# A change to a kernel

A Trainium2 kernel in raw Bass. Each change is traced through the code before it is run; then its result is given, and at the end why.

## The inputs

From the reference program:

~~~python
D_MODEL = 1024
BATCH = 1
SEQ = 512
DEPTH = 2
DEC_BATCH = 1
DEC_SEQ = 32
PAST_LEN = 128
CHUNK = 64
N_PAIRS = DEPTH // 2
EPS = 1e-6
NEG_INF = -1e30
ROPE_THETA = 500000.0
HEAD_DIM = 64
ROT_DIM = HEAD_DIM // 4
Q_BLOCK = 128
POOL_WINDOWS = (2, 4, 8, 16)
POOL_GROUP = D_MODEL // 8
D_A = len(POOL_WINDOWS) * POOL_GROUP
POOL_STATE = max(POOL_WINDOWS) - 1
H_B = D_MODEL // 128
HKV_B = 2
GQA_B = H_B // HKV_B
WINDOW = 128
WIN_CHUNKS = WINDOW // CHUNK
D_B = H_B * HEAD_DIM
D_EVEN_IN = D_A + D_B + 2 * HKV_B * HEAD_DIM
H_C = 4
DK_C = 64
DV_C = 128
GATE_RANK = 16
GATE_NORM = 16.0
D_CQK = H_C * DK_C
D_C = H_C * DV_C
H_D = 4
HD_D = 64
D_D = H_D * 2 * HD_D
D_ODD_IN = 2 * D_CQK + 2 * D_C + GATE_RANK + 3 * D_D
D_FF = 2816
CONV_W = 3
kernel_name = 'hybrid_streaming_encoder_step'
_drawn_inputs = setup_inputs
def setup_inputs(seed: int = 0) -> dict:
    key = jax.random.key(seed)
    ks = iter(list(jax.random.split(key, 32)))
    def nrm(shape, scale):
        return scale * jax.random.normal(next(ks), shape, jnp.float32)
    def gain(shape):
        return 1.0 + 0.05 * jax.random.normal(next(ks), shape, jnp.float32)
    swa_rows = min(WINDOW, PAST_LEN)
    return {
        'x_prompt': nrm((BATCH, SEQ, D_MODEL), 1.0),
        'x_sample': nrm((DEC_BATCH, DEC_SEQ, D_MODEL), 1.0),
        'cache_pool': nrm((N_PAIRS, DEC_BATCH, POOL_STATE, D_A), 1.0),
        'cache_swa_k': nrm((N_PAIRS, DEC_BATCH, swa_rows, HKV_B, HEAD_DIM), 1.0),
        'cache_swa_v': nrm((N_PAIRS, DEC_BATCH, swa_rows, HKV_B, HEAD_DIM), 1.0),
        'state_gla': nrm((N_PAIRS, DEC_BATCH, H_C, DK_C, DV_C), 0.5),
        'cache_diff_k': nrm((N_PAIRS, DEC_BATCH, PAST_LEN, H_D, 2, HD_D), 1.0),
        'cache_diff_v': nrm((N_PAIRS, DEC_BATCH, PAST_LEN, H_D, 2 * HD_D), 1.0),
        'cache_ffn_conv': nrm((DEPTH, DEC_BATCH, CONV_W - 1, D_FF), 1.0),
        'norm_mix_w': gain((DEPTH, D_MODEL)),
        'norm_ffn_w': gain((DEPTH, D_MODEL)),
        'final_norm_w': gain((D_MODEL,)),
        'even_w_in': nrm((N_PAIRS, D_MODEL, D_EVEN_IN), D_MODEL ** -0.5),
        'pool_w': nrm((N_PAIRS, len(POOL_WINDOWS), POOL_GROUP, POOL_GROUP), POOL_GROUP ** -0.5),
        'pool_scale': gain((N_PAIRS, D_A)),
        'swa_sinks': nrm((N_PAIRS, H_B), 1.0),
        'even_w_out': nrm((N_PAIRS, D_A + D_B, D_MODEL), (D_A + D_B) ** -0.5),
        'odd_w_in': nrm((N_PAIRS, D_MODEL, D_ODD_IN), D_MODEL ** -0.5),
        'gla_w_gate2': nrm((N_PAIRS, GATE_RANK, D_CQK), GATE_RANK ** -0.5),
        'gla_b_gate': nrm((N_PAIRS, D_CQK), 0.1),
        'gla_norm_w': gain((N_PAIRS, DV_C)),
        'diff_lambda': nrm((N_PAIRS, 4, HD_D), 0.1),
        'diff_norm_w': gain((N_PAIRS, 2 * HD_D)),
        'odd_w_out': nrm((N_PAIRS, D_C + D_D, D_MODEL), (D_C + D_D) ** -0.5),
        'ffn_w_up': nrm((DEPTH, D_MODEL, 2 * D_FF), D_MODEL ** -0.5),
        'ffn_conv_w': nrm((DEPTH, CONV_W, D_FF), 0.5),
        'ffn_conv_b': nrm((DEPTH, D_FF), 0.02),
        'ffn_w_down': nrm((DEPTH, D_FF, D_MODEL), D_FF ** -0.5),
    }
def setup_inputs(seed=0):
    import zlib
    import numpy as np
    out = dict(_drawn_inputs(seed))
    spreads = {}
    factors = {'swa_sinks': 8.0, 'gla_norm_w': 3.62, 'diff_norm_w': 3.914, 'ffn_conv_b': 3.719}
    for name, (base, spread) in spreads.items():
        noise = np.random.default_rng([zlib.crc32(name.encode()), seed]).standard_normal(out[name].shape)
        drawn = base * np.exp(spread * noise) if base else spread * noise
        out[name] = jnp.asarray(drawn.astype(out[name].dtype))
    for name, factor in factors.items():
        out[name] = (out[name] * factor).astype(out[name].dtype)
    return out
~~~

## The kernel

This version passes the check below. Parts that the changes do not touch are left out, as marked.

~~~python
import math
from contextlib import ExitStack
import concourse.bass as bass
import numpy as np
from concourse import mybir
F32 = mybir.dt.float32
F32R = mybir.dt.float32r
BF16 = mybir.dt.bfloat16
ALU = mybir.AluOpType
ACT = mybir.ActivationFunctionType
AX = mybir.AxisListType
P = 128
# ... lines 13 to 16 left out
KC = D // P
FF = 2816
FC = FF // P
# ... lines 20 to 30 left out
EVEN_IN, ODD_IN, OUT, UP, DOWN_PARTS = 10, 25, 8, 2 * FC, 3
DOWN = KC * DOWN_PARTS
DOWN_ORDER = [(0, 0), (0, 1), (1, 0), (1, 1), (0, 2), (1, 2)]
S_EVEN_OUT = EVEN_IN
S_UP = [EVEN_IN + OUT, 0]
S_DOWN = [S_UP[0] + UP, 0]
S_ODD_IN = S_DOWN[0] + DOWN
S_ODD_OUT = S_ODD_IN + ODD_IN
S_UP[1] = S_ODD_OUT + OUT
# ... lines 40 to 55 left out
X_ODD = 3 * KC
# ... lines 57 to 62 left out
def build(nc, io):
    ctx = ExitStack()
    with ctx:
# ... lines 66 to 83 left out
        y_hi, y_lo = y_both[:, 0], y_both[:, 1]
# ... lines 85 to 192 left out
        in_even, in_odd = sem("in_even"), sem("in_odd")
        in_w = [sem(f"in_w{r}") for r in range(RAW)]
        out_done = sem("out_done")
        ticks = sem("ticks")
        w_hi_done, w_ready, stacked = sem("w_hi_done"), sem("w_ready"), sem("stacked")
        slab_done, mid_done = sem("slab_done"), sem("mid_done")
        sum_ready = sem("sum_ready")
        turned, side_mm = sem("turned"), sem("side_mm")
        s_ready, p_turned, o_ready = sem("s_ready"), sem("p_turned"), sem("o_ready")
        att_ready, og_ready = sem("att_ready"), sem("og_ready")
        head_sum = sem("head_sum")
        act, vec = sem("act"), sem("vec")
        sq_ready, rms_ready, h_hi_done = sem("sq_ready"), sem("rms_ready"), sem("h_hi_done")
        evac = sem("evac")
        silu_in, gated = sem("silu_in"), sem("gated")
        gla_hi, gla_lo = sem("gla_hi"), sem("gla_lo")
        v_out = sem("v_out")
        e_ready, pT_out, y_hi_done = sem("e_ready"), sem("pT_out"), sem("y_hi_done")
        gate_l, decays = sem("gate_l"), sem("decays")
        gelu_ready, ffn_hi = sem("gelu_ready"), sem("ffn_hi")
        gate_out, val_out = sem("gate_out"), sem("val_out")
        hsq_ready, hrms_ready = sem("hsq_ready"), sem("hrms_ready")
        setup = sem("setup")
        sum_add, h_ready = sem("sum_add"), sem("h_ready")
        x_upd, x_low = sem("x_upd"), sem("x_low")
        diff_ready = sem("diff_ready")
        y_lo_done = sem("y_lo_done")
        negm, p_norm = sem("negm"), sem("p_norm")
        gate_z, cum_ready, gla_in = sem("gate_z"), sem("cum_ready"), sem("gla_in")
        att_out, st_ready = sem("att_out"), sem("st_ready")
        head_out = sem("head_out")
        og_read, head_y = sem("og_read"), sem("head_y")
        gate_apart, val_apart = sem("gate_apart"), sem("val_apart")
        edge_in, tap_ready = sem("edge_in"), sem("tap_ready")
        conv_ready, y_f, y_ready = sem("conv_ready"), sem("y_f"), sem("y_ready")
        lam_sum, lam_exp = sem("lam_sum"), sem("lam_exp")
        in_cache = sem("in_cache")
        y_out, y_out_pool = sem("y_out"), sem("y_out_pool")
        last_rstd, x_weighed = sem("last_rstd"), sem("x_weighed")
        x_one, sq_one = sem("x_one"), sem("sq_one")
# ... lines 233 to 240 stand in the diff
            for place in range(2):
                count = ODD_FILL[u][place]
# ... lines 243 to 249 stand in the diff
            if b == 4:
                return (SEQ, SMP), (SEQ, PAST + SMP), [("cache", P), (4, SMP)]
            lo = max(b - 1, 0)
            return (b * P, P), (lo * P, (b + 1 - lo) * P), [(t, P) for t in range(lo, b + 1)]
        def odd_block(b):
            if b == 4:
                return (SEQ, SMP), (SEQ, PAST + SMP), [("cache", P), (4, SMP)]
            return (b * P, P), (0, (b + 1) * P), [(t, P) for t in range(b + 1)]
        def s_even(u):
            b = u % 2
            return psum[:, 2 * b:2 * b + 2, :].rearrange("p c (h k) -> p (c h) k", h=2)
        class Order:
            def __init__(self, eng, own):
                self.eng, self.own, self.n = eng, own, {}
                self.last = None
            def __call__(self, ins, sem_=None):
                s = self.own if sem_ is None else sem_
                ins.then_inc(s, 1)
                self.n[s.name] = self.n.get(s.name, 0) + 1
                self.last = (s, self.n[s.name])
                return self.n[s.name]
            def wait(self):
                self.eng.wait_ge(*self.last)
        def in_acc(first, n):
            return 1 if first and n == 2 else 2 + n % 2
        def settle(eng):
            eng.wait_ge(in_const, 16)
        block = ctx.enter_context(nc.Block())
        @block.sync
        def _(sp):
            def load(s, r):
                sp.dma_start(w_raw[:, r], io["weights"][s]).then_inc(in_w[r], 16)
            load(0, 0)
            for c in range(KC):
                sp.dma_start(x[:, c], io["x"][:, c]).then_inc(in_x[c], 16)
            load(1, 1)
            for s in range(RAW, RING):
                sp.wait_ge(w_ready, s - RAW + 1)
                load(s, s % RAW)
            with sp.Fori(1, NSLAB // RING) as i:
# ... lines 290 to 303 left out
        def _(pool):
            pool.memset(tick[:, :], 0.0).then_inc(ticks, 1)
            def split(i, k, first=False):
                s = RING * i + k
                pool.wait_ge(in_w[k % RAW], (RING // RAW) * 16 * i + 16 * (k // RAW + 1))
                if not first:
                    pool.wait_ge(ticks, 1)
                    pool.wait_ge(slab_done, s - RING + 1)
# ... lines 312 to 346 left out
        def _(pe):
            def tiles(acc, s, pairs, first, last):
                for n, (kt, xh, xl) in enumerate(pairs):
                    wh = w_hi[:, s % RING, kt * P:(kt + 1) * P]
                    wl = w_lo[:, s % RING, kt * P:(kt + 1) * P]
                    for half in range(2):
                        cols = slice(half * HALF, (half + 1) * HALF)
                        out = psum[:, 2 * acc + half, 0:HALF]
                        pe.matmul(out, wh, xh[:, cols], start=first and n == 0, stop=False)
                        pe.matmul(out, wh, xl[:, cols], start=False, stop=False)
                        ins = pe.matmul(out, wl, xh[:, cols], start=False, stop=last and n == len(pairs) - 1)
                return ins
# ... lines 359 to 384 left out
            def in_projection(n_norm, s0, ev0, chunks, side):
                for n in range(chunks):
                    pe.wait_ge(w_ready, s0 + n + 1)
# ... lines 388 to 392 left out
                    for c in range(ahead, KC):
                        if n_norm and n == 0 and c == KC - 2:
                            pe.wait_ge(w_ready, s0 + 2)
                            tiles(in_acc(False, 1), s0 + 1, h_tiles(0, 2), True, False)
                        if n == 0:
                            pe.wait_ge(h_ready, KC * n_norm + c + 1)
                        if n_norm and n == 0:
                            ins = low_rank(in_acc(False, n), s0 + n, c)
                        else:
                            ins = tiles(in_acc(n_norm == 0, n), s0 + n, h_tiles(c, c + 1), c == 0, c == KC - 1)
                        if n_norm == 0 and n == 2 and c == 1:
                            total(n_norm, 0)
                    ins.then_inc(slab_done, 1)
# ... lines 406 to 408 left out
            def out_chunk(s, m, acc, yh, yl, c0):
                pe.wait_ge(w_ready, s + 1)
                part = [(4 * (m % 2) + c, yh[:, c0 + c], yl[:, c0 + c]) for c in range(4)]
                tiles(acc, s, part, True, True).then_inc(slab_done if m % 2 else mid_done, 1)
            def ffn(layer, n_norm, upd0):
                s0, d0, f0 = S_UP[layer], S_DOWN[layer], FC * layer
                def up(i, k, fresh=False):
                    pe.wait_ge(w_ready, RING * i + (s0 + k + 1))
                    if not fresh:
                        pe.wait_ge(val_out if k % 2 else gate_out, 2 * i + (f0 + k // 2 - 1))
                    for c in range(KC):
                        ins = tiles_apart(k, s0 + k, c, h_both[:, :, c], c == 0, c == KC - 1)
                    ins.then_inc(slab_done, 1)
                pe.wait_ge(w_ready, s0 + 2)
                for c in range(KC):
                    pe.wait_ge(h_ready, KC * n_norm + c + 1)
                    for k in range(2):
                        ins = tiles_apart(k, s0 + k, c, h_both[:, :, c], c == 0, c == KC - 1)
                        if c == KC - 1:
                            ins.then_inc(slab_done, 1)
# ... lines 429 to 435 left out
                def down(i, q):
                    for at_, (half, part) in enumerate(DOWN_ORDER):
# ... lines 438 to 440 left out
                        if part == 0:
                            pe.wait_ge(x_upd, 4 * i + (upd0 + j - 1))
# ... lines 443 to 448 left out
                        ins.then_inc(slab_done, 1)
# ... lines 450 to 516 left out
            def out_fill(s_out, m, upd0, ev):
                if m >= 1:
                    pe.wait_ge(x_upd, upd0 + m)
                elif s_out == S_EVEN_OUT:
# ... lines 521 to 523 left out
                out_chunk(s_out + m // 2, m, 3, y_hi, y_lo, 0)
# ... lines 525 to 528 left out
            for u, (b, c) in enumerate(EU):
# ... lines 530 to 537 left out
                if u in EVEN_FILL:
                    out_fill(S_EVEN_OUT, EVEN_FILL[u], 0, EVEN_IN)
# ... lines 540 to 544 left out
            for m in range(len(EVEN_FILL), KC):
                out_fill(S_EVEN_OUT, m, 0, EVEN_IN)
            pe.wait_ge(y_lo_done, 9)
            for m in range(KC):
                pe.wait_ge(x_upd, KC + m - 1)
                out_chunk(S_EVEN_OUT + 4 + m // 2, m, 2 + m % 2, h_hi, h_lo, 4)
# ... lines 551 to 640 left out
            def odd_scores(u):
                b, h = OU[u]
# ... lines 643 to 647 left out
                    pe.wait_ge(in_cache, 32)
                elif u == 1:
                    pe.wait_ge(hrms_ready, 5)
                else:
                    pe.wait_ge(pT_out, 10 + u - 1)
                for c in (1, 0):
                    rows = slice(64 * c, 64 * c + 64)
                    S = psum[0:nq, 2 * (u % 2) + c, 0:nk]
                    ins = pe.matmul(S, d_qT[rows, h, q0:q0 + nq], d_kT[rows, h, k0:k0 + nk],
                                    start=True, stop=b == 4)
                    if b < 4:
                        ins = pe.matmul(psum[0:nq, 2 * (u % 2) + c, nk - CHUNK:nk], mask_q[rows, 0], mask_k[rows],
                                        start=False, stop=True)
                    ins.then_inc(s_ready, 1)
            def odd_values(u):
                b, h = OU[u]
                (_, nq), _, runs = odd_block(b)
                pe.wait_ge(pT_out, 10 + u + 1)
                if h == 0 and b >= 1:
                    pe.wait_ge(head_out, b)
                for kb, (t, kn) in enumerate(runs):
                    v = d_vc[0:kn, h * P:(h + 1) * P] if t == "cache" else o_dv[0:kn, t, h * P:(h + 1) * P]
                    ins = pe.matmul(psum[:, 4, h * nq:(h + 1) * nq], v, d_probsT[u % 2][0:kn, kb * nq:(kb + 1) * nq],
                                    start=kb == 0, stop=kb == len(runs) - 1)
                ins.then_inc(o_ready, 1)
            def odd_head_sums(b):
                nq = TILES[b][1]
                pe.wait_ge(hsq_ready, 5 + b + 1)
                pe.matmul(psum[:, 5, 0:4 * nq], ones, sq_h[:, 0:4 * nq], start=True, stop=True).then_inc(head_sum, 1)
            def gate_fill(e, k0, k1):
                s = S_ODD_IN + ODD_PROJ + e
                if k0 == 0:
                    pe.wait_ge(w_ready, s + 1)
                    pe.wait_ge(evac, EVEN_IN + ODD_PROJ + e if e else EVEN_IN + ODD_PROJ - 1)
                ins = tiles(3, s, h_tiles(k0, k1), k0 == 0, k1 == KC)
                if k1 == KC:
                    ins.then_inc(slab_done, 1)
            def gla_fill(m, c0, c1):
                s = S_ODD_OUT + m // 2
                if c0 == 0:
# ... lines 688 to 699 stand in the diff
                item, k0, k1 = fill_at[u, place]
                if item < 4:
                    gate_fill(item, k0, k1)
                else:
                    gla_fill(item - 4, k0, k1)
            odd_scores(0)
            odd_scores(1)
            odd_fill(-1, 1)
            for u, (b, h) in enumerate(OU):
                (q0, nq), _, runs = odd_block(b)
                pe.wait_ge(p_norm, 20 + u + 1)
                for kb, (_, kn) in enumerate(runs):
                    ins = pe.transpose(psum[0:kn, 2 * (u % 2), kb * nq:(kb + 1) * nq],
                                       d_probs[u % 2][0:nq, 0, kb * P:kb * P + kn], ident[0:nq, 0:nq])
                ins.then_inc(p_turned, 1)
                if u >= 1:
                    odd_values(u - 1)
                odd_fill(u, 0)
                if u + 2 < len(OU):
                    odd_scores(u + 2)
                odd_fill(u, 1)
                if h == 1 and b >= 1:
                    odd_head_sums(b - 1)
            odd_values(19)
            gla_fill(6, 0, 4)
            odd_head_sums(4)
# ... lines 726 to 732 stand in the diff
            pe.matmul(psum[:, 4, 0:ONE], ones, sumsq[:, 0:ONE], start=True, stop=False)
            pe.matmul(psum[:, 5, 0:TWO], ones, sumsq[:, ONE:T], start=True, stop=False)
            pe.wait_ge(sq_one, 1)
            pe.matmul(psum[:, 4, 0:ONE], ones, sq[:, (KC - 1) % 2, 0:ONE], start=False, stop=True).then_inc(sum_ready, 1)
            pe.wait_ge(sq_ready, KC * 5)
            pe.matmul(psum[:, 5, 0:TWO], ones, sq[:, (KC - 1) % 2, ONE:T], start=False, stop=True).then_inc(sum_ready, 1)
        @block.scalar
        def _(ac):
            o = Order(ac, act)
            loop = [None]
            def square(c, n, i=None):
                if i is not None:
                    settle(ac)
                o(ac.activation(sq[:, c % 2], x[:, c] if i is None else x[:, 4 * i + c], ACT.Square), sq_ready)
            def norm_hi(c, n, i=None):
                ch = c if i is None else 4 * i + c
                if i is not None:
                    settle(ac)
                w = norm_w[:, n, c:c + 1] if i is None else norm_w[:, n, bass.ds(ch, 1)]
                ac.activation(h_hi[:, ch], x[:, ch], ACT.Copy, scale=w).then_inc(h_hi_done, 1)
            def rms(n, acc):
                if n:
                    load_tables(EXP_LN_SET)
                ac.wait_ge(sum_ready, n + 1)
                o(ac.activation(halves(rstd), pair(acc), ACT.Ln, bias=eps, scale=1.0 / D))
                o.wait()
                o(ac.activation(rstd[:, :], rstd[:, :], ACT.Exp, scale=-0.5), rms_ready)
            def load_tables(which):
                nc.scalar.add_instruction(mybir.InstLoadActFuncSet(
                    name=nc.get_next_instruction_name(), engine=mybir.EngineType.Activation,
                    act_func_set_id=which, ins=[], outs=[]))
            def dma(dst, src, s):
                ac.dma_start(dst, src).then_inc(s, 16)
            def ffn(layer, n_norm, upd0):
                s0, d0, f0, g0 = S_UP[layer], S_DOWN[layer], FC * layer, sums(n_norm + 1)
                def high(i, p):
                    ac.wait_ge(y_f, 2 * i + (f0 + p))
                    settle(ac)
                    ac.activation(y_hi[:, 2 * i + (p - 1)], sq[:, 1 - p], ACT.Copy).then_inc(ffn_hi, 1)
                def chunk(i, p):
                    f = 2 * i + p
                    one = slice(f, f + 1) if isinstance(i, int) else bass.ds(f, 1)
                    ac.wait_ge(slab_done, 4 * i + (s0 + 2 * p + 1))
# ... lines 776 to 782 left out
                    ac.wait_ge(slab_done, 4 * i + (s0 + 2 * p + 2))
# ... lines 784 to 795 left out
                if n_norm < 3:
                    with ac.Fori(0, 2) as i:
                        for j in range(4):
                            ac.wait_ge(x_upd, 4 * i + (upd0 + j + 1))
# ... lines 800 to 804 left out
                for c in range(KC - 1):
                    ac.wait_ge(x_upd, upd0 + c + 1)
# ... lines 807 to 816 left out
                ac.wait_ge(x_upd, upd0 + c + 1)
# ... lines 818 to 826 left out
            def out_norm(n, upd0, early):
                for m in range(KC):
                    ac.wait_ge(x_upd, upd0 + m + 1)
# ... lines 830 to 848 left out
            def pooled(p, g, acc):
                ac.wait_ge(side_mm, p)
                ac.activation(halves(y_hi[:, g]), pair(acc), ACT.Copy,
# ... lines 852 to 911 left out
            ac.wait_ge(x_upd, 3 * KC)
# ... lines 913 to 923 left out
            for n in range(ODD_PROJ):
# ... lines 925 to 950 left out
                if n >= GLA_SLOT0:
# ... lines 952 to 960 left out
                    elif k >= 2:
# ... lines 962 to 977 left out
            def odd_exp(u):
                b, h = OU[u]
                (_, nq), (_, nk), _ = odd_block(b)
                sm = small[0:nq, u % 2]
                if u >= 2:
                    ac.wait_ge(p_turned, 10 + u - 1)
                ac.wait_ge(negm, 20 + u + 1)
                for c in (1, 0):
                    ac.activation(d_probs[u % 2][0:nq, c, 0:nk], psum[0:nq, 2 * (u % 2) + c, 0:nk],
                                  ACT.Exp, bias=sm[:, 4 + c:5 + c], scale=0.125,
                                  accum_out=sm[:, 8 + c:9 + c]).then_inc(e_ready, 1)
            def odd_turned(u):
                b, h = OU[u]
                (q0, nq), _, runs = odd_block(b)
                ac.wait_ge(p_turned, 10 + u + 1)
                ac.wait_ge(o_ready, 10 + u - 1)
                bank = psum[:, 2 * (u % 2), :]
                if b < 4:
                    n = len(runs) * P
                    ac.activation(d_probsT[u % 2][:, 0:n], bank[:, 0:n], ACT.Copy).then_inc(pT_out, 1)
                else:
                    ac.activation(d_probsT[u % 2][:, 0:nq], bank[:, 0:nq], ACT.Copy)
                    ac.activation(d_probsT[u % 2][0:SMP, nq:2 * nq], bank[0:SMP, nq:2 * nq], ACT.Copy)\
                        .then_inc(pT_out, 1)
            def head_squares(b):
                nq = TILES[b][1]
                ac.wait_ge(head_out, b + 1)
                ac.wait_ge(head_sum, 5 + b)
                ac.activation(sq_h[:, 0:4 * nq], head_t[:, 0:4 * nq], ACT.Square).then_inc(hsq_ready, 1)
            def head_rstd(b):
                nq = TILES[b][1]
                ac.wait_ge(head_sum, 5 + b + 1)
                o(ac.activation(r_h[:, 0:4 * nq], psum[:, 5, 0:4 * nq], ACT.Ln, bias=eps, scale=1.0 / P))
                o.wait()
                ac.activation(r_h[:, 0:4 * nq], r_h[:, 0:4 * nq], ACT.Exp, scale=-0.5).then_inc(hrms_ready, 1)
            def head_hi(b):
                q0, nq = TILES[b]
                ac.wait_ge(head_y, 5 + b + 1)
                ac.activation(d_hi[:, :, q0:q0 + nq], head_t[:, 0:4 * nq].rearrange("p (h q) -> p h q", h=4),
                              ACT.Copy).then_inc(y_hi_done, 1)
            def gate_silu(e):
                ac.wait_ge(evac, EVEN_IN + ODD_PROJ + e + 1)
                ac.activation(g_raw[:, e], g_raw[:, e], ACT.Silu).then_inc(silu_in, 1)
                load_tables(EXP_LN_SET)
            def gate_hi(e):
                ac.wait_ge(gated, e + 1)
                ac.activation(y_hi[:, e], o_og[:, e], ACT.Copy).then_inc(gla_hi, 1)
            odd_exp(0)
# ... lines 1026 to 1043 stand in the diff
            dma(io["state_new"][:, 0], o_st[:, 0], out_done)
            dma(io["state_new"][:, 1], o_s_out[:, :], out_done)
            dma(io["diff_k_new"][:, :, 0:SEQ], d_kT[:, :, 0:SEQ], out_done)
            dma(io["diff_k_new"][:, :, SEQ:T], d_kT[:, :, SEQ + PAST:KEYS], out_done)
            out_norm(3, X_ODD + KC, KC)
            ac.wait_ge(out_done, 16 * 14)
            ffn(1, 3, X_ODD + 2 * KC)
        @block.vector
        def _(ve):
            o = Order(ve, vec)
            def clear_sum(n):
                if n:
                    ve.wait_ge(sum_ready, n)
                o(ve.memset(sumsq[:, :], 0.0))
            def add_square(c, n, i=0):
                ve.wait_ge(sq_ready, 4 * i + (KC * n + c + 1))
                ve.tensor_tensor(sumsq[:, :], sumsq[:, :], sq[:, c % 2], ALU.add).then_inc(sum_add, 1)
            def norm_low(c, n, i=None):
                ch = c if i is None else 4 * i + c
                ve.wait_ge(h_hi_done, KC * n + c + 1 if i is None else 4 * i + (KC * n + c + 1))
                if i is not None:
                    settle(ve)
                w = norm_w[:, n, c:c + 1] if i is None else norm_w[:, n, bass.ds(ch, 1)]
                ve.scalar_tensor_tensor(h_lo[:, ch], x[:, ch], w, h_hi[:, ch].bitcast(F32),
                                        ALU.mult, ALU.subtract).then_inc(h_ready, 1)
            def inverse_rms(n):
                ve.wait_ge(rms_ready, n + 1)
            def grouped(dst, acc, gap):
                for src, c, w in pieces(acc):
                    at_ = c + gap + (gap if c >= SEQ else 0)
                    ins = ve.tensor_tensor(dst[:, at_:at_ + w], src, rstd[:, c:c + w], ALU.mult)
                return ins
# ... lines 1076 to 1084 stand in the diff
                    if m:
                        if m - 1 < early:
                            norm_low(m - 1, n)
                        ve.wait_ge(sum_add, sums(n) + m - 1)
                        add_square(m - 1, n)
                for m in range(min(early, KC - 1), KC):
                    if m == min(early + 2, KC):
                        ve.wait_ge(sum_add, sums(n) + KC - 1)
                        add_square(KC - 1, n)
                    norm_low(m, n)
                if early == KC:
                    ve.wait_ge(sum_add, sums(n) + KC - 1)
                    add_square(KC - 1, n)
            def ffn(layer, n_norm, upd0):
                s0, d0, f0 = S_UP[layer], S_DOWN[layer], FC * layer
                def low(i, p):
                    f = 2 * i + (p - 1)
                    ve.wait_ge(ffn_hi, 2 * i + (f0 + p))
                    settle(ve)
                    ve.tensor_tensor(y_lo[:, f], sq[:, 1 - p], y_hi[:, f].bitcast(F32), ALU.subtract).then_inc(y_ready, 1)
                def fold(acc, rest):
                    two = psum[:, 2 * acc + 1, 0:TWO]
                    ve.tensor_tensor(two, two, rest, ALU.add).then_inc(vec, 1)
                    return two
                def chunk(i, p):
                    f = 2 * i + p
                    one = slice(f, f + 1) if isinstance(i, int) else bass.ds(f, 1)
                    g, c = gate[p], conv[p]
                    def tap(j):
                        return conv_w[:, layer, one, j]
                    ve.wait_ge(slab_done, 4 * i + (s0 + 2 * p + 1))
                    if layer or not (isinstance(i, int) and i == 0):
                        ve.wait_ge(conv_ready, 2 * i + (f0 + p - 1))
                    settle(ve)
                    at_ = 10 * i + (vec0 + 5 * p)
                    ve.tensor_tensor(g[:, 2:2 + ONE], psum[:, 4 * p, 0:ONE], rstd[:, 0:ONE], ALU.mult)
                    ve.wait_ge(gate_apart, 2 * i + (f0 + p + 1))
                    two = fold(2 * p, gate_rest)
                    ve.wait_ge(vec, at_ + 1)
                    ve.tensor_tensor(g[:, 2 + ONE:2 + SEQ], two[:, 0:SEQ - ONE], rstd[:, ONE:SEQ], ALU.mult)
# ... lines 1125 to 1139 left out
                    ve.wait_ge(slab_done, 4 * i + (s0 + 2 * p + 2))
# ... lines 1141 to 1165 left out
                def down(i, j):
                    ve.wait_ge(slab_done, 12 * i + (d0 + 6 * (j // 2) + 4 + j % 2 + 1))
# ... lines 1168 to 1176 left out
                    ve.tensor_tensor(xm[:, ONE:T], xm[:, ONE:T], psum[:, acc + 1, TWO:2 * TWO],
                                     ALU.add).then_inc(x_upd, 1)
# ... lines 1179 to 1245 left out
            def pooled_low(p, g, acc):
                ve.wait_ge(y_hi_done, p)
                o(ve.scalar_tensor_tensor(halves(y_lo[:, g]), pair(acc), const("pool_scale")[:, g:g + 1],
                                          halves(y_hi[:, g]).bitcast(F32), ALU.mult, ALU.subtract), y_lo_done)
            for n in range(EVEN_IN):
                acc = in_acc(True, n)
                ve.wait_ge(slab_done, n + 1)
# ... lines 1253 to 1259 left out
                elif n == 3:
# ... lines 1261 to 1266 left out
                    pooled_low(n - 5, n - 5, (n - 5) % 2)
                if n in (4, 6):
                    pool_windows(n // 2)
            def even_max(u):
                b, c = EU[u]
                (_, nq), (_, nk), _ = even_block(b)
                sm = small[0:nq, u % 2]
                for g in range(2):
                    a, d = 2 * g, 2 * g + 2
                    sink = const("sinks")[0:nq, 4 * g + 2 * c:4 * g + 2 * c + 2]
                    ve.wait_ge(s_ready, 2 * u + g + 1)
                    o(ve.tensor_reduce(sm[:, a:d], s_even(u)[0:nq, a:d, 0:nk], AX.X, ALU.max))
                    o.wait()
                    o(ve.scalar_tensor_tensor(sm[:, a:d], sm[:, a:d], 0.125, sink, ALU.mult, ALU.max))
                    o.wait()
                    o(ve.tensor_scalar(sm[:, 4 + a:4 + d], sm[:, a:d], -1.0, None, ALU.mult))
                    o(ve.tensor_tensor(sm[:, 12 + a:12 + d], sink, sm[:, a:d], ALU.subtract), negm)
            def even_normalise(u):
                b, _ = EU[u]
                (_, nq), (_, nk), _ = even_block(b)
                sm = small[0:nq, u % 2]
                for c in range(2):
                    a, d = 2 * c, 2 * c + 2
                    inv = sm[:, 20 + a:20 + d]
                    ve.wait_ge(e_ready, 2 * u + c + 1)
                    o(ve.tensor_tensor(inv, sm[:, 8 + a:8 + d], sm[:, 16 + a:16 + d], ALU.add))
                    o.wait()
                    o(ve.reciprocal(inv, inv))
                    o.wait()
                    pr = probs[u % 2][0:nq, :].rearrange("p (h k) -> p h k", h=4)[:, a:d, 0:nk]
                    o(ve.tensor_tensor(pr, pr, inv.unsqueeze(2).broadcast_to([nq, 2, nk]), ALU.mult), p_norm)
            def even_low(b):
                (q0, nq), _, _ = even_block(b)
                ve.wait_ge(y_hi_done, 4 + b + 1)
                o(ve.tensor_tensor(h_lo[:, 4:8, q0:q0 + nq], psum[:, 4 + b % 2, 0:4 * nq].rearrange("p (j q) -> p j q", j=4),
                                   h_hi[:, 4:8, q0:q0 + nq].bitcast(F32), ALU.subtract), y_lo_done)
            even_max(0)
            even_max(1)
            pooled_low(4, 0, 3)
            even_normalise(0)
            for u, (b, c) in enumerate(EU):
# ... lines 1308 to 1320 stand in the diff
            out_norm(S_EVEN_OUT, 0, 1, 4)
            ve.wait_ge(out_done, 16 * 7)
            ffn(0, 1, 2 * KC)
            inverse_rms(2)
            ve.wait_ge(in_odd, 16 * NODD)
            lp = o_lp[:, :].rearrange("p (a b d) -> p a b d", a=2, b=2)
            o(ve.tensor_tensor(lp[:, :, 0], lp[:, :, 0], lp[:, :, 1], ALU.mult))
            o.wait()
            o(ve.tensor_reduce(lam[:, 0:2], lp[:, :, 0], AX.X, ALU.add), lam_sum)
            o(ve.tensor_scalar(dnorm[:, :], const("diff_norm"), 1.0 - LAMBDA_INIT, None, ALU.mult))
            ve.wait_ge(lam_exp, 1)
            o(ve.tensor_tensor(lam[:, 4:5], lam[:, 2:3], lam[:, 3:4], ALU.subtract))
            o.wait()
            o(ve.tensor_scalar(lam[:, 5:6], lam[:, 4:5], LAMBDA_INIT, None, ALU.add))
            state_n = [0]
            for n, kind in enumerate(ODD_CHUNKS):
                acc = 2 + n % 2
                src = pair(acc)
                ve.wait_ge(slab_done, S_ODD_IN + n + 1)
                if kind == "cr":
                    o(ve.tensor_tensor(halves(o_cr[0:48, :]), src[0:48], halves(rstd[0:48, :]), ALU.mult), evac)
                elif kind == "cq":
                    o(ve.scalar_tensor_tensor(halves(o_q[:, n - 1]), src, 0.125, halves(rstd), ALU.mult, ALU.mult), evac)
                elif kind == "ck":
                    o(ve.tensor_tensor(halves(o_k[:, n - 3]), src, halves(rstd), ALU.mult), evac)
                elif kind in ("cv", "dv"):
                    if n >= 7:
                        ve.wait_ge(turned, n - 5 if n < 10 else 6 + (n - 11) // 2)
                    o(ve.tensor_tensor(halves(oz[:, n % 2]), src, halves(rstd), ALU.mult), evac)
                if n == 5:
                    scale_rope(o_rope)
                if n == 1:
                    o.wait()
                    o(ve.memset(resets, 1.0))
                    o.wait()
                    o(ve.memset(resets[:, 0:SEQ].rearrange("p (n c) -> p n c", c=CHUNK)[:, :, 0:1], 0.0))
                    o(ve.memset(resets[:, SEQ:SEQ + 1], 0.0))
                    o(ve.memset(o_st[:, 0], 0.0))
                    ve.wait_ge(side_mm, 5)
                    for j in range(2):
                        gt = gate_tmp[j]
# ... lines 1362 to 1435 left out
            def odd_max(u):
                b, h = OU[u]
                (_, nq), (_, nk), _ = odd_block(b)
                sm = small[0:nq, u % 2]
                ve.wait_ge(s_ready, 20 + 2 * u + 2)
                o(ve.tensor_reduce(sm[:, 0:2], psum[0:nq, 2 * (u % 2):2 * (u % 2) + 2, 0:nk], AX.X, ALU.max))
                o.wait()
                o(ve.tensor_scalar(sm[:, 4:6], sm[:, 0:2], -0.125, None, ALU.mult), negm)
            def odd_normalise(u):
                b, h = OU[u]
                (_, nq), (_, nk), _ = odd_block(b)
                sm = small[0:nq, u % 2]
                p0, p1 = d_probs[u % 2][0:nq, 0, 0:nk], d_probs[u % 2][0:nq, 1, 0:nk]
                ve.wait_ge(e_ready, 20 + 2 * u + 2)
                o(ve.reciprocal(sm[:, 20:22], sm[:, 8:10]))
                o.wait()
                o(ve.tensor_scalar(p1, p1, sm[:, 21:22], lam[0:nq, 5:6], ALU.mult, ALU.mult))
                o.wait()
                o(ve.scalar_tensor_tensor(p0, p0, sm[:, 20:21], p1, ALU.mult, ALU.subtract), p_norm)
            def head_copy(b):
                nq = TILES[b][1]
                ve.wait_ge(o_ready, 10 + 4 * b + 4)
                if b:
                    ve.wait_ge(y_lo_done, 9 + b)
                o(ve.tensor_copy(head_t[:, 0:4 * nq], psum[:, 4, 0:4 * nq]), head_out)
            def head_scale(b):
                nq = TILES[b][1]
                ve.wait_ge(hrms_ready, 5 + b + 1)
                o(ve.scalar_tensor_tensor(head_t[:, 0:4 * nq], head_t[:, 0:4 * nq], dnorm[:, :], r_h[:, 0:4 * nq],
                                          ALU.mult, ALU.mult), head_y)
            def head_low(b):
                q0, nq = TILES[b]
                ve.wait_ge(y_hi_done, 9 + b + 1)
                o(ve.tensor_tensor(d_lo[:, :, q0:q0 + nq], head_t[:, 0:4 * nq].rearrange("p (h q) -> p h q", h=4),
                                   d_hi[:, :, q0:q0 + nq].bitcast(F32), ALU.subtract), y_lo_done)
            def gate_in(e):
                ve.wait_ge(slab_done, S_ODD_IN + ODD_PROJ + e + 1)
                o(ve.tensor_tensor(halves(g_raw[:, e]), pair(3), halves(rstd), ALU.mult), evac)
            def gate_mix(e):
                ve.wait_ge(silu_in, e + 1)
                o(ve.tensor_tensor(o_og[:, e], o_og[:, e], g_raw[:, e], ALU.mult), gated)
# ... lines 1477 to 1487 stand in the diff
                    head_copy(b - 1)
                if u + 2 < len(OU):
                    odd_max(u + 2)
                if h == 2 and b >= 1:
# ... lines 1492 to 1511 stand in the diff
            out_norm(S_ODD_OUT, KC, 3, KC)
            ve.wait_ge(out_done, 16 * 14)
            ffn(1, 3, X_ODD + 2 * KC)
            ve.wait_ge(last_rstd, 1)
            for c in VECTOR_LAST:
                ve.scalar_tensor_tensor(halves(x[:, c]), halves(x[:, c]), norm_w[:, 4, c:c + 1], pair(3),
                                        ALU.mult, ALU.mult).then_inc(y_out, 1)
_INS = {"x": (P, KC, T), "weights": (NSLAB, P, 1024), "consts": (P, NCONST), "pool_w": (P, 4, P),
        "swa_v": (P, P), "rope": (P, 2, T), "swa_k": (P, P), "pool_past": (P, 4, PS), "gate_w": (48, 256),
        "lambda": (P, 256), "state": (P, 256), "diff_k": (P, 4, P), "diff_v": (P, 512)}
_OUTS = {"y": (P, KC * T), "pool_new": (P, 4, 2, PS), "swa_v_new": (2, P, P), "swa_k_new": (P, 2, P),
         "state_new": (P, 2, 256), "diff_k_new": (P, 4, T), "diff_v_new": (T, 512), "tails": (P, 2, FC, 4)}
def lay_out(i):
    f = {k: np.asarray(v) for k, v in i.items()}
    out = {}
    tok = np.concatenate([f["x_prompt"][0], f["x_sample"][0]])
    out["x"] = np.ascontiguousarray(tok.T.reshape(KC, P, T).transpose(1, 0, 2))
    w = np.zeros((NSLAB, P, KC, P), np.float32)
    def columns(m):
        return m.reshape(m.shape[0] // P, P, m.shape[1] // P, P).transpose(2, 1, 0, 3)
    e = f["even_w_in"][0]
    q = e[:, 512:1024].reshape(D, 2, 4, 64).transpose(0, 2, 1, 3).reshape(D, 512)
    w[0:EVEN_IN] = columns(np.concatenate([e[:, 128:512], e[:, 1152:1280], e[:, 1024:1152], q, e[:, 0:128]], 1))
    def out_slabs(m, s):
        for half in range(2):
            t = m[512 * half:512 * (half + 1)].reshape(4, P, 4, 2, P)
            w[s + 4 * half:s + 4 * half + 4] = t.transpose(2, 1, 3, 0, 4).reshape(4, P, KC, P)
    eo = f["even_w_out"][0]
    eo = np.concatenate([eo[0:512], eo[512:].reshape(2, 4, 64, D).transpose(1, 0, 2, 3).reshape(512, D)])
    out_slabs(eo, S_EVEN_OUT)
    oi = f["odd_w_in"][0]
    swap = [0, 2, 1, 3]
    heads = lambda m: m.reshape(D, 4, P)[:, swap].reshape(D, 512)
    cr = np.zeros((D, P), np.float32)
    cr[:, 0:16] = cr[:, 32:48] = oi[:, 1536:1552]
    dvk = np.stack([oi[:, 2576:3088].reshape(D, 4, P), oi[:, 2064:2576].reshape(D, 4, P)], 2).reshape(D, 1024)
    w[S_ODD_IN:S_ODD_OUT] = columns(np.concatenate(
        [cr, oi[:, 0:512], heads(oi[:, 512:1024]), dvk, oi[:, 1552:2064], heads(oi[:, 1024:1536])], 1))
    oo = f["odd_w_out"][0]
    out_slabs(np.concatenate([oo[0:512].reshape(4, P, D)[swap].reshape(512, D), oo[512:]]), S_ODD_OUT)
# ... lines 1552 to 1628 left out
~~~

## The check

Each version is built for the chip and then run in the instruction-level simulator with its race detector on. The run must end, and the outputs must be finite and agree with the reference within bounds. A version can fail by a data race, a semaphore race, a deadlock, NaN or inf, wrong values, a read of memory that it has not written, or a refusal by the build. The simulator fills memory that was never written with NaN and refuses most reads of bytes that still belong to an earlier tile. The race detector takes semaphore waits and drains, with what follows from them, as order. Queue order serves between TensorE's matmuls and transposes, except in the row-tile case below; on another engine it does not order a compute instruction's write after an earlier compute instruction's read, whatever the distance. It also counts as data races, when nothing orders them, two engines on one PSUM bank and 32-partition quadrant, reads included; two matmuls from different row tiles of one tiling mode into one bank and quadrant; and two Pool instructions in which different Q7 cores both read or both write the same 16 partitions, the cores being counted from each operand's start partition. A wait on an engine's compute instruction covers its earlier compute instructions. Most reads of SBUF or PSUM bytes last written under another tensor's name are refused, padding included.

## Change 1, to the kernel above

~~~diff
--- before.py
+++ after.py
@@ -233,8 +233,8 @@
         EU = [(b, c) for b in range(5) for c in range(2)]
         OU = [(b, h) for b in range(5) for h in range(4)]
         EVEN_FILL = {0: 0, 1: 1, 2: 2, 4: 3, 6: 4, 8: 5, 9: 6}
-        ODD_FILL = {-1: (0, 8), 0: (1, 2), 1: (1, 2), 2: (1, 1), 3: (1, 3), 4: (1, 3), 5: (1, 3), 6: (1, 3),
-                    7: (1, 1), 8: (0, 1), 9: (0, 1)} | {u: (1, 1) for u in range(10, 20)}
+        ODD_FILL = {-1: (0, 7), 0: (1, 2), 1: (1, 2), 2: (1, 1), 3: (1, 3), 4: (1, 3), 5: (1, 3), 6: (1, 3),
+                    7: (1, 1), 8: (0, 1), 9: (0, 1), 19: (1, 2)} | {u: (1, 1) for u in range(10, 19)}
         FILL_SIZE = [KC] * 4 + [4] * KC
         fill_at, fill_end, done, item = {}, {}, 0, 0
         for u in range(-1, 20):
@@ -243,7 +243,7 @@
                 fill_at[u, place] = (item, done, done + count)
                 done += count
                 if done == FILL_SIZE[item]:
-                    fill_end[u] = item
+                    fill_end[u, place] = item
                     done, item = 0, item + 1
         assert done == 0 and item == 10
         def even_block(b):
@@ -688,12 +688,12 @@
                     pe.wait_ge(w_ready, s + 1)
                     if m == 0:
                         pe.wait_ge(evac, EVEN_IN + ODD_IN)
-                    else:
-                        pe.wait_ge(x_upd, X_ODD + m)
+                    elif m != KC - 2:
+                        pe.wait_ge(x_upd, X_ODD + min(m, KC - 2))
                 for c in range(c0, c1):
                     if m == 0:
                         pe.wait_ge(gla_lo, c + 1)
-                    ins = tiles(3, s, [(4 * (m % 2) + c, y_hi[:, c], y_lo[:, c])], c == 0, c == 3)
+                    ins = tiles(0 if m == KC - 2 else 3, s, [(4 * (m % 2) + c, y_hi[:, c], y_lo[:, c])], c == 0, c == 3)
                 if c1 == 4:
                     ins.then_inc(slab_done if m % 2 else mid_done, 1)
             def odd_fill(u, place):
@@ -726,7 +726,8 @@
             gla_fill(7, 0, 4)
             pe.wait_ge(y_lo_done, 9 + 5)
             for m in range(KC):
-                pe.wait_ge(x_upd, X_ODD + KC + m - 1)
+                if m:
+                    pe.wait_ge(x_upd, X_ODD + KC + m - 1)
                 out_chunk(S_ODD_OUT + 4 + m // 2, m, 2 + m % 2, d_hi, d_lo, 0)
             ffn(1, 3, X_ODD + 2 * KC)
             pe.wait_ge(sum_add, sums(5) - 1)
@@ -1026,18 +1027,18 @@
             odd_exp(1)
             for u, (b, h) in enumerate(OU):
                 odd_turned(u)
-                if fill_end.get(u - 1, 4) < 4:
-                    gate_silu(fill_end[u - 1])
-                if fill_end.get(u - 2, 4) < 4:
-                    gate_hi(fill_end[u - 2])
+                if 1 <= u < len(OU) - 1:
+                    odd_exp(u + 1)
+                if fill_end.get((u, 0), 4) < 4:
+                    gate_silu(fill_end[u, 0])
                 if h == 0 and b >= 1:
                     head_squares(b - 1)
                 if h == 2 and b >= 1:
                     head_rstd(b - 1)
                 if h == 3 and b >= 1:
                     head_hi(b - 1)
-                if u + 2 < len(OU):
-                    odd_exp(u + 2)
+                if fill_end.get((u - 1, 0), 4) < 4:
+                    gate_hi(fill_end[u - 1, 0])
             head_squares(4)
             head_rstd(4)
             head_hi(4)
@@ -1076,9 +1077,8 @@
             def add_out(slab, value, acc, m):
                 ve.wait_ge(slab, value)
                 ve.tensor_tensor(halves(x[:, m]), halves(x[:, m]), pair(acc), ALU.add).then_inc(x_upd, 1)
-            def out_first(s0, m, mid0, upd0):
-                if m >= 0:
-                    add_out(slab_done if m % 2 else mid_done, (s0 if m % 2 else mid0) + m // 2 + 1, 3, m)
+            def out_first(s0, m, mid0, acc=3):
+                add_out(slab_done if m % 2 else mid_done, (s0 if m % 2 else mid0) + m // 2 + 1, acc, m)
             def out_norm(s0, mid0, n, early):
                 for m in range(KC):
                     add_out(slab_done if m % 2 else mid_done, (s0 + 4 if m % 2 else mid0 + 4) + m // 2 + 1, 2 + m % 2, m)
@@ -1308,13 +1308,13 @@
                 if u + 1 < len(EU):
                     even_normalise(u + 1)
                 if u in EVEN_FILL:
-                    out_first(S_EVEN_OUT, EVEN_FILL[u], 0, 0)
+                    out_first(S_EVEN_OUT, EVEN_FILL[u], 0)
                 if c == 0 and b >= 1:
                     even_low(b - 1)
                 if u + 2 < len(EU):
                     even_max(u + 2)
             for m in range(len(EVEN_FILL), KC):
-                out_first(S_EVEN_OUT, m, 0, 0)
+                out_first(S_EVEN_OUT, m, 0)
             even_low(4)
             clear_sum(1)
             o.wait()
@@ -1477,11 +1477,17 @@
             def gate_low(e):
                 ve.wait_ge(gla_hi, e + 1)
                 o(ve.tensor_tensor(y_lo[:, e], o_og[:, e], y_hi[:, e].bitcast(F32), ALU.subtract), gla_lo)
+            def fill_out(item):
+                if item < 4:
+                    gate_in(item)
+                else:
+                    out_first(S_ODD_OUT, item - 4, KC)
             odd_max(0)
             odd_max(1)
             odd_normalise(0)
-            gate_in(0)
             for u, (b, h) in enumerate(OU):
+                if (u, 0) in fill_end:
+                    fill_out(fill_end[u, 0])
                 if u + 1 < len(OU):
                     odd_normalise(u + 1)
                 if h == 0 and b >= 1:
@@ -1492,20 +1498,17 @@
                     head_scale(b - 1)
                 if h == 3 and b >= 1:
                     head_low(b - 1)
-                if fill_end.get(u - 2, 4) < 4:
-                    gate_low(fill_end[u - 2])
-                if fill_end.get(u - 1, 4) < 4:
-                    gate_mix(fill_end[u - 1])
-                if u in fill_end:
-                    if fill_end[u] < 4:
-                        gate_in(fill_end[u])
-                    else:
-                        out_first(S_ODD_OUT, fill_end[u] - 4, KC, 0)
+                if fill_end.get((u - 2, 0), 4) < 4:
+                    gate_low(fill_end[u - 2, 0])
+                if fill_end.get((u - 1, 0), 4) < 4:
+                    gate_mix(fill_end[u - 1, 0])
+                if (u, 1) in fill_end:
+                    fill_out(fill_end[u, 1])
             head_copy(4)
             out_first(S_ODD_OUT, 6, KC, 0)
             head_scale(4)
-            out_first(S_ODD_OUT, 7, KC, 0)
             head_low(4)
+            out_first(S_ODD_OUT, 7, KC)
             ve.wait_ge(head_sum, 10)
             o(ve.memset(sumsq[:, :], 0.0))
             o.wait()
~~~

### Trace

1. Hunks, in order.
- `ODD_FILL`: new counts for -1 and 19; fill work goes to acc 3 (banks 6, 7).
- `fill_end` is keyed by `(u, place)`.
- `gla_fill`: m = 6 uses acc 0 (banks 0, 1) with no `x_upd` wait; m = 7 waits `X_ODD + 6`.
- Last PE loop: m = 0 loses its `x_upd` wait (acc 2, banks 4, 5).
- ACT loop: `odd_exp(u + 1)` moves right behind `odd_turned(u)`; `gate_silu` and `gate_hi` get new keys.
- `out_first`: the `upd0` argument and the guard go; `acc=3` is added.
- Even calls drop one argument.
- `fill_out` is new on DVE; `gate_in(0)` moves into the loop.
- DVE loop: place-0 fills are drained at the top, place-1 fills at the bottom; `out_first` 7 goes behind `head_low(4)`.

2. Fill table by hand. Sizes are 8,8,8,8, then 4 each. Total: 7+3+3+2+16+2+1+1+18+3 = 56 = 32+24, so the assert `item == 10` holds.
- Item 0: (-1,1) covers 0..6, (0,0) ends it.
- Item 1 ends at (3,0), item 2 at (5,0), item 3 at (7,0).
- Item 4 (m = 0): (7,1) c=0, (8,1) c=1, (9,1) c=2, (10,0) c=3.
- m = 1 ends at (12,0), m = 2 at (14,0), m = 3 at (16,0), m = 4 at (18,0).
- m = 5 takes c=0 at (18,1), c=1 at (19,0), c=2,3 at (19,1), and ends there.

3. Do zero counts break the build, since `tiles` returns `ins` unbound for an empty list? The zero places are (-1,0), (8,0) and (9,0). The first is never called. The other two are item 4 with c0 = c1 = 1 and 2: `for c in range(c0, c1)` is empty, and `ins` is read only when `c1 == 4`. It closes.

4. Is every exponential still issued once? `odd_exp(0)`, `odd_exp(1)`, then u = 1..18 give 2..19. All 20 are there, in order, so the `e_ready` counts keep their meaning.

5. Can the three engines lock? Iteration u:
- PE waits p_norm(u) (DVE iteration u-1), transposes, runs values(u-1) after turned(u-1), fills, then scores(u+2) after turned(u).
- ACT turned(u) needs those transposes and values(u-2). `odd_exp(u+1)` needs p_turned of u-1 and negm(u+1), which DVE issued in iteration u-1 from scores(u+1).
- DVE drains (u,0), which PE issues before scores(u+2), then normalise(u+1) meets exp(u+1), then max(u+2) meets scores(u+2).

At u = 0, DVE `gate_in(0)` waits for the slab PE finishes at (0,0), and PE got there on p_norm(0), issued before the DVE loop. No cycle.

6. Gate chain. For item 0: gate_in at DVE 0, silu at ACT 0, mix at DVE 1, hi at ACT 1 behind exp(2), low at DVE 2. ACT's hi waits the mix, which sits behind normalise(2); that needs exp(2), already issued ahead of it. Item 3: in 7, silu 7, mix 8, hi 8, low 9. At u = 7 ACT also has `head_hi(0)` behind `gate_silu(3)`; the silu waits only for `gate_in(3)` at the top of DVE 7, so `head_low` gets its `y_hi_done`.

PE needs `gla_lo` 1, 2, 3, 4 at (7,1), (8,1), (9,1), (10,0); DVE gives them in iterations 2, 5, 7, 9. Each is ahead of the PE iteration or in the same one on work that does not depend on that fill. The wait `evac >= EVEN_IN + ODD_IN` at (7,1) is met by `gate_in(3)`: ODD_PROJ is 21 from ODD_IN = 25 with four gates, so 10 + 21 + 4 = 35. It closes.

7. Banks 6, 7 between fills. Gate e > 0 waits `evac` of gate_in(e-1): item 1 starts at (0,1), and the drain is at the top of DVE 0. m = 1 starts at (10,1) on `x_upd` X_ODD+1 = 25, given at the top of DVE 10. m = 5 starts at (18,1) on X_ODD+5, given at the top of DVE 18. No fill overwrites an unread one.

8. Are banks 0 and 1 free when m = 6 writes them without an `x_upd` wait? Their last user is u = 18. Bank 0 holds its transposes, read by turned(18); `odd_values(19)` just ahead waits `pT_out` 30, turned(19), and a wait covers ACT's earlier instructions. Bank 1 holds S of u = 18: read by `odd_max(18)` (negm before exp) and exp(18), and p_norm(18) was waited on by PE. The 64-row score matmuls into these banks ended before those reads, so the row-tile rule is not touched. u = 19 lives in banks 2, 3. It closes.

9. Does DVE read the right banks? `out_first(S_ODD_OUT, 6, KC, 0)` is unchanged text, but its fourth argument is now `acc`, so it reads `pair(0)`, matching PE. It waits `mid_done` 8 + 3 + 1 = 12; the eight even out halves gave 8, and m = 0, 2, 4, 6 give 12. Meanwhile PE writes bank 5 (head sums) and banks 6, 7 (m = 7). The final out chunks use banks 4..7. The next visible user of low banks is ffn, behind `h_ready`, a later DVE increment. No conflict.

10. m = 7 in acc 3 waits X_ODD+6, meaning updates 0..5 are done; m = 5 was the last reader of banks 6, 7. m = 6 is elsewhere, so 6 is the exact number. DVE gives m = 5 at the end of iteration 19.

11. Removed wait at m = 0 of the last loop. Bank 4 was read by `head_copy(4)`, bank 5 by ACT `head_rstd(4)`. PE waits `y_lo_done` 14, from `head_low(4)`, which follows head_hi(4), head_scale(4) and hrms. Both reads are ordered. m = 1 writes banks 6, 7 on `x_upd` X_ODD+KC = 32, which includes `out_first` 7. m = 2 waits 33, the first update of `out_norm`. It closes.

12. End of DVE: `head_low(4)` needs `head_sum` 10, which PE issues before `gla_fill(7)`, and that fill needs only X_ODD+6. `out_first` 7 follows. No cycle in either order.

13. Reuse of shared rows with the moved exponentials. exp(u+1) writes `d_probs[(u+1)%2]` and sm 8:10, last read by normalise(u-1) and transposes(u-1); the wait `p_turned` 10+u covers both through p_norm. `odd_max(u+2)` overwrites sm 4:6, read by exp(u), which precedes turned(u) on ACT, and scores(u+2) waits for turned(u). normalise(u+1) rewrites sm 20:22 only after e_ready(u+1), behind the same chain, so DVE's write after its own read has a semaphore path.

14. Head buffers. exp(u+1) now precedes the head work, but squares, rstd and hi keep their order. Bank 5 is rewritten by head sums(b) after hsq(b), behind rstd(b-1) on ACT. `gate_silu` still ends with `load_tables(EXP_LN_SET)` before the next exp. The Trainium skill's ScalarE page warns that a function absent from the active set yields garbage; that reload, together with Copy and Square being filler in every set, keeps the order sound, while the Silu load itself is not altered.

15. Even path: both `out_first` calls pass three arguments, default acc 3, as PE's `out_chunk(..., 3, ...)` writes. Aliasing of `g_raw`, `sumsq` and similar rests on lines left out; `gate_hi` keeps its iterations 1, 4, 6, 8.

16. Weighing: counts, banks and waits agree, and no fault was found. The riskiest new access is the m = 6 write into banks 0, 1; it is closed by `pe.wait_ge(pT_out, 10 + u + 1)` in `odd_values(19)` with p_norm(18). What remains is aliasing in unseen allocations. The forecast is a pass.

Verdict before the run: it passes the check (chance of passing: 90 in 100).

### Result

The version passed the check.

## Why change 1 passed

A near version deadlocked:

~~~text
DeadlockException: Deadlock detected!
simulate(): machine quiescent with 35 timeline(s) still parked — deadlock:
  core 0 I-340: parked on SemWait { wait: SyncWait { sync_type: semaphore, id: 118, ant_name: Some("slab_done"), wait_mode: sem_ge_reg, wait_value: None, wait_reg: Some("Pool_tmp_296") }, receive_overhead_ns: 35 }
  core 0 I-4029: parked on SemWait { wait: SyncWait { sync_type: semaphore, id: 141, ant_name: Some("pT_out"), wait_mode: sem_ge_imm, wait_value: Some(18), wait_reg: None }, receive_overhead_ns: 29 }
[cut]
~~~

From that version to this one:

~~~diff
--- before.py
+++ after.py
@@ -1032,6 +1032,4 @@
                 if fill_end.get((u, 0), 4) < 4:
                     gate_silu(fill_end[u, 0])
-                if fill_end.get((u - 1, 0), 4) < 4:
-                    gate_hi(fill_end[u - 1, 0])
                 if h == 0 and b >= 1:
                     head_squares(b - 1)
@@ -1040,4 +1038,6 @@
                 if h == 3 and b >= 1:
                     head_hi(b - 1)
+                if fill_end.get((u - 1, 0), 4) < 4:
+                    gate_hi(fill_end[u - 1, 0])
             head_squares(4)
             head_rstd(4)
~~~

The tightest place is u = 6, where b = 1 and h = 2. Item 2 ends at (5, 0), so ACT issues `gate_hi(2)` in iteration 6, and it waits `gated` 3 from DVE's `gate_mix(2)`. That mix is also in DVE iteration 6, behind `head_scale(0)`, which waits `hrms_ready` 6 from ACT's `head_rstd(0)`. ACT therefore has to issue `head_rstd(b - 1)` first. The `gate_hi(fill_end[u - 1, 0])` call placed after the head work keeps that true.

The near version put the call above the head work: gate_hi(2) waits for the mix, the mix for head_scale(0), and that for the head_rstd(0) queued behind gate_hi(2). ACT never reaches `odd_turned(7)`, the increment that brings `pT_out` to 18. PE gets to iteration 7, since `normalise(7)` precedes `head_scale(0)`, and its `odd_scores(9)` waits `pT_out` for 10 + 9 - 1 = 18. That is likely I-4029; the Pool wait on `slab_done` is likely downstream. The rule, in-order issue on each engine with blocking waits, follows from the code and fits the message.

Before the change, gate_hi also preceded the head work, but item 2 ended at iteration 4 and its mix ran in DVE iteration 5, ahead of `head_scale(0)`.

On a chip. No chip run of this version is shown, and a pass in the simulator leaves that open.

The trace in hindsight. The forecast was right. Step 6 carried the gate-chain verdict, yet it traced only items 0 and 3. The dangerous one is item 2, in at DVE 5, with mix and hi both in iteration 6 beside `head_scale(0)` and `head_rstd(0)`. Step 5's cycle search left out the head work and every gate step after `gate_in`, and step 14 noted only that the head work keeps its order. Step 16 named the banks 0 and 1 write as the riskiest access, where the near run shows the ACT order to be the fragile point. The run settles, for the simulator, the aliasing doubt left in steps 15 and 16, which rested on left-out lines, and the bank reuse in steps 8 to 11.

To carry over. When a change shifts work between loop iterations on several in-order engines, list for every item, not only the first and last, which other cross-engine waits share its iteration, and check that the two engines issue both exchanges in compatible orders.
